# Two-layer transformer with windowed, differential and latent attention and gated recurrence

A Trainium2 kernel in raw Bass, and a series of changes to it. Each change is traced through the code, then its result is given.

The kernel streams 100 weight panels through two `RAW` slots; the scalar engine rounds each panel into `WH`, the Pool engine writes the remainder into `WL`, and the tensor engine forms each product from three float32r matmuls. Panels alternate between `PG` banks 0-1 and 2-3, and the vector engine evacuates them and raises `evac`. Windowed attention runs in units of a head, the other two in units of a head or head pair and a query block: scores in `PG`, logits and probabilities on the vector engine, exponentials on the scalar engine, transposes and value products in `PX`. SBUF buffers are placed at fixed kilobyte offsets, and many share the same bytes at different times. Counting semaphores such as `panel_done`, `evac`, `v_copied` and `m_ready` order the engines against one another, and dependent instructions within the scalar and vector engines.

## The inputs

The reference program's inputs, by name, type and shape:

~~~text
x: float32 [1, 512, 1024]
attn_pre_g: float32 [1, 1024]
w_in: float32 [1, 1024, 2304]
swa_sinks: float32 [1, 8]
swa_out_g: float32 [1, 512]
diff_lq1: float32 [1, 64]
diff_lk1: float32 [1, 64]
diff_lq2: float32 [1, 64]
diff_lk2: float32 [1, 64]
diff_subln_g: float32 [1, 128]
w_out: float32 [1, 1024, 1024]
attn_post_g: float32 [1, 1024]
ffn_pre_g: float32 [1, 1024]
w_up: float32 [1, 1024, 8192]
conv_w: float32 [1, 3, 8192]
conv_b: float32 [1, 8192]
w_down: float32 [1, 4096, 1024]
ffn_post_g: float32 [1, 1024]
norm_gain_2: float32 [1, 1024]
w_in_2: float32 [1, 1024, 6856]
b_merge_2: float32 [1, 2048]
kv_norm_gain_2: float32 [1, 128]
w_uk_2: float32 [1, 16, 128, 64]
w_uv_2: float32 [1, 16, 128, 64]
idx_ln_gain_2: float32 [1, 64]
idx_ln_bias_2: float32 [1, 64]
w_attn_proj_2: float32 [1, 1024, 1024]
conv_w_2: float32 [1, 4, 1024]
conv_b_2: float32 [1, 1024]
w_rg_a_2: float32 [1, 16, 64, 64]
b_rg_a_2: float32 [1, 1024]
w_rg_x_2: float32 [1, 16, 64, 64]
b_rg_x_2: float32 [1, 1024]
lru_lambda_2: float32 [1, 1024]
w_rnn_proj_2: float32 [1, 1024, 1024]
w_out_2: float32 [1, 1024, 1024]
final_norm_gain_2: float32 [1024]
~~~

## The kernel

This version passes the check below. Parts that the changes do not touch are left out, as marked.

~~~python
from contextlib import ExitStack
import concourse.bass as bass
from concourse import mybir
F32 = mybir.dt.float32
F32R = mybir.dt.float32r
I32 = mybir.dt.int32
ALU = mybir.AluOpType
ACT = mybir.ActivationFunctionType
AX_X = mybir.AxisListType.X
P = 128
S = 512
D = 1024
DC = D // P
NB = S // P
HD = 64
SWA_PAIRS = 4
DIFF_HEADS = 4
MLA_HEADS = 16
IDX_HEADS = 8
TOPK = 128
EPS = 1e-6
SCALE = HD ** -0.5
FAR = 1e30
LAMBDA_INIT = 0.2
SLOPES_1 = sorted([2.0 ** -(i + 1) for i in range(8)] + [2.0 ** -(0.5 * (2 * i + 1)) for i in range(4)], reverse=True)
SLOPES_2 = [2.0 ** (-8.0 * (i + 1) / MLA_HEADS) for i in range(MLA_HEADS)]
STAGES = [("in1", 8), ("in1v", 1), ("out1", 4), ("up0", 8), ("up1", 8), ("dn0", 4), ("up2", 8), ("dn1", 4),
          ("up3", 8), ("dn2", 4), ("dn3", 4), ("in2a", 7), ("xr", 4), ("rg", 8), ("wr", 4),
          ("ga", 4), ("mga", 4), ("ap", 4), ("out2", 4)]
FIRST, NPANELS = {}, 0
# ... lines 31 to 33 left out
COLS, NCOLS = {}, 0
# ... lines 35 to 41 left out
    def __init__(self, sem):
        self.sem, self.n = sem, 0
    def __call__(self, ins):
        ins.then_inc(self.sem, 1)
        self.n = self.n + 1
def build(nc, panels, xT, cols_in, lamv_in, wi_in, rgw_in, uk_in, uv_in, outT):
    spill = nc.dram_tensor("x2_spill", (P, DC, S), F32, kind="Internal").ap()
    with ExitStack() as ctx:
        KB = 1024
# ... lines 51 to 59 left out
        def sem(name):
            return ctx.enter_context(nc.semaphore(name))
        XT = at("XT", [P, DC, S], 0)
        XH = at("XH", [P, DC, S], 16, F32R)
        XL = at("XL", [P, DC, S], 32, F32R)
        WH = at("WH", [P, 2, DC, 256], 48, F32R)
        WL = at("WL", [P, 2, DC, 256], 64, F32R)
        RAW = at("RAW", [P, 2, DC * 256], 80)
        PROJ = at("PROJ", [P, 18, S], 96)
        VA = at("VA", [P, NB, P], 132)
        VB = at("VB", [P, DIFF_HEADS, NB, P], 134)
        MIX = at("MIX", [P, DC, S], 142)
        SQ1 = at("SQ1", [P, DC, S], 142)
        DS4 = at("DS4", [P, NB, 256], 158)
        PSW = at("PSW", [P, 3, NB, 256], 162)
        PD = [at(f"PD{k}", [P, 2, S], 162 + 4 * k) for k in range(3)]
        PTW = [at(f"PTW{k}", [P, NB, 256], kb) for k, kb in enumerate((186, 124))]
        PTD = at("PTD", [P, 2, NB, S], 174)
        MR = at("MR", [P, S], 194)
        DH = at("DH", [P, 2, S], 190)
        MSQ = at("MSQ", [P, DC, S], 96)
        Y1 = at("Y1", [P, DC, S], 142)
        SQY = at("SQY", [P, DC, S], 96)
        AH = at("AH", [P, 2, DC, S], 96, F32R)
        AL = at("AL", [P, 2, DC, S], 128, F32R)
        FA = at("FA", [P, DC, S], 160)
        U = at("U", [P, 2, 2, S], 176)
        C = at("C", [P, 2, 2, S], 184)
        Z = at("Z", [P, 2, S], 192)
        SQF = at("SQF", [P, DC, S], 96)
        QT = at("QT", [P, 8, S], 96)
        CKV = at("CKV", [P, 2, S], 112)
        CKT = at("CKT", [P, NB, P], 116)
        XR = at("XR", [P, 8, S], 118)
        GR = at("GR", [P, 8, S], 134)
        RH = at("RH", [P, 8, S], 118, F32R)
        RL = at("RL", [P, 8, S], 134, F32R)
        GA = at("GA", [P, 8, S], 150)
        MGA = [at(f"MGA{k}", [P, 2, S], kb) for k, kb in enumerate((4, 134, 138, 146))]
        OLO = at("OLO", [P, 8, S], 96, F32R)
        QI = at("QI", [P, 4, S], 150)
        QIH = at("QIH", [P, 4, S], 118, F32R)
        QIL = at("QIL", [P, 4, S], 126, F32R)
        KIH = at("KIH", [P, S], 134, F32R)
        KIL = at("KIL", [P, S], 136, F32R)
        CSQ = at("CSQ", [P, 2, S], 158)
        KC = at("KC", [P, S], 162)
        WIH = at("WIH", [P, DC, 8], 164, F32R)
        WIL = at("WIL", [P, DC, 8], 164.25, F32R)
        WIR = at("WIR", [P, DC, 8], 164.5)
        WXT = at("WXT", [P, S], 187)
        MD = at("MD", [P, 1152], 166)
        RLU = at("RLU", [P, 2, S], 191)
        XC = at("XC", [P, 2, 2, S], 171)
        RGT = at("RGT", [P, 4, 2, S], 179)
        M2 = at("M2", [P, 8, S], 171)
        SG = at("SG", [P, 2, S], 191)
        RGW = at("RGW", [P, 2, 8, P], 0)
        UK = at("UK", [P, 8, P], 8)
        UV = at("UV", [P, MLA_HEADS, HD], 12)
        PM = [at(f"PM{k}", [P, 2, S], kb) for k, kb in enumerate((118, 122, 0))]
        PTM = at("PTM", [P, 2, NB, S], 126)
        OL = at("OL", [P, 2, S], 142)
        SGA = at("SGA", [P, 2, S], 146)
        QLH = at("QLH", [P, 2, S], 187, F32R)
        QLL = at("QLL", [P, 2, S], 191, F32R)
        CKH = at("CKH", [P, S], 114, F32R)
        CKL = at("CKL", [P, S], 204, F32R)
        SQ2 = at("SQ2", [P, DC, S], 118)
        COL = at("COL", [P, NCOLS], 196)
        EC = at("EC", [P, S], 198)
        IDN = at("IDN", [P, P], 200)
# ... lines 132 to 134 left out
        R = at("R", [P, S], 201)
        LV = at("LV", [P, 4, HD], 205)
        SM = at("SM", [P, 224], 206)
        PG = ctx.enter_context(nc.psum_tensor("PG", [P, 4, S], F32))
        PX = ctx.enter_context(nc.psum_tensor("PX", [P, 4, S], F32))
        def col(name, k, n=1):
            return COL[:, COLS[name] + k:COLS[name] + k + n] if isinstance(k, int) else \
                COL[:, bass.ds(k + COLS[name], n)]
        SMN = [0]
        def small(n):
            SMN[0] += n
            assert SMN[0] <= 224
            return SM[:, SMN[0] - n:SMN[0]]
        LAM = small(1)
        LDOT = small(2)
        NEG_SP4 = small(8)
        POS_SP4 = small(8)
        HALF_B = small(16)
        SP = small(24)
        SINK8 = small(8)
        SUBLN = small(1)
        EPST = small(1)
        MX = small(4)
        MX3 = small(6)
        NM = small(12)
        DEN = small(12)
        ES = small(4)
        M8 = small(24)
        WX = small(32)
        NM3 = small(6)
        DEN3 = small(6)
        RTL = small(1)
        WORD = small(1)
# ... lines 168 to 184 left out
        def once(name):
            if name not in pe_sig:
                pe_sig[name] = sem(name)
            return pe_sig[name]
# ... lines 189 to 200 left out
        def mla_slot(u):
            return (max(u - 2, 0) // 8 + FIRST["ga"][0]) % 2
        def xT_chunks(k):
            return xT.rearrange("(c p) n -> p c n", p=P)[:, 2 * k:2 * k + 2, :]
        @block.sync
        def _(sp):
            sp.dma_start(COL[:], cols_in).then_inc(loaded_c, 16)
            sp.dma_start(RAW[:, 0, :], panels[0]).then_inc(raw_in[0], 16)
            for k in range(0, 4, 2):
                sp.dma_start(XT[:, 2 * k:2 * k + 2, :], xT_chunks(k)).then_inc(loaded_x[k], 16)
            sp.dma_start(RAW[:, 1, :], panels[1]).then_inc(raw_in[1], 16)
            sp.dma_start(LV[:], lamv_in).then_inc(loaded_lam, 16)
# ... lines 213 to 229 left out
            def lo(s, value):
                pool.wait_ge(w_hi, value)
                pool.tensor_tensor(WL[:, s].rearrange("p a b -> p (a b)"), RAW[:, s, :],
                                   WH[:, s].rearrange("p a b -> p (a b)").bitcast(F32), ALU.subtract)\
                    .then_inc(w_lo, 1)
# ... lines 235 to 255 left out
        def _(pe):
            def one_panel(p, s, xh=XH, xl=XL, ready=None):
                pe.wait_ge(w_lo, p + 1)
                if not (isinstance(p, int) and p < 2):
                    pe.wait_ge(evac, p - 1)
                order = [(m, c) for m in range(2) for c in range(DC)]
                if ready is not None:
                    order = [(m, c) for c in range(DC) for m in range(2)]
                for m, c in order:
                    if ready is not None and m == 0:
                        pe.wait_ge(ready[0], ready[1] + c + 1)
                    ms = slice(m * P, (m + 1) * P)
                    o = PG[:, 2 * s + m, :]
                    pe.matmul(o, WH[:, s, c, ms], xh[:, c, :], start=(c == 0), stop=False)
                    pe.matmul(o, WH[:, s, c, ms], xl[:, c, :], start=False, stop=False)
                    mm = pe.matmul(o, WL[:, s, c, ms], xh[:, c, :], start=False, stop=(c == DC - 1))
                mm.then_inc(panel_done, 1)
            def panel_piece(p, piece):
# ... lines 274 to 282 left out
                if piece == 7:
                    mm.then_inc(panel_done, 1)
            def gemm(name, xh=XH, xl=XL, ready=None, after={}):
                p0, _ = FIRST[name]
                peeled = 1 + max([-1, *after, 0 if ready else -1, 1 if p0 == 0 else -1])
                for k in range(peeled):
                    one_panel(p0 + k, (p0 + k) % 2, xh, xl, ready if k == 0 else None)
                    if k in after:
                        after[k]()
                pairs(pe, name, lambda p, k, b, i: one_panel(p, (p0 + peeled + b) % 2, xh, xl), peeled)
            def mean_square(name, parts, bank=1):
                for k, (signal, value, tile) in enumerate(parts):
                    pe.wait_ge(signal, value)
                    mm = pe.matmul(PX[:, bank, :], O1024[:], tile, start=(k == 0), stop=(k == len(parts) - 1))
                mm.then_inc(once(name + "_sum"), 1)
            def gemm_sums(name, norm, src, xh=XH, xl=XL, ready=None):
                gemm(name, xh, xl, ready)
                acc, sq = once(norm + "_acc"), once(norm + "_sq")
                mean_square(norm, [(acc, 1, src[:, 0, :]), (acc, 1, src[:, 1, :]), (sq, 4, src[:, 6, :]), (sq, 4, src[:, 7, :])])
            def gemm_norm(name, norm, src, ready, more={}):
                acc = once(norm + "_acc")
                gemm(name, ready=(once(ready), 0),
                     after={0: lambda: mean_square(norm, [(acc, 1, src[:, 0, :]), (acc, 1, src[:, 1, :])]), **more})
            pe.wait_ge(consts, 3)
            gemm_norm("in1", "n1", SQ1, "x1_split")
            def turn_values(t, bank):
                tile = 5 if t == 0 else 13 + t
                for b in range(NB):
                    mm = pe.transpose(PX[:, bank, b * P:(b + 1) * P], PROJ[:, tile, b * P:(b + 1) * P], IDN[:])
                mm.then_inc(once("v_turned"), 1)
            pe.wait_ge(evac, FIRST["in1v"][0])
            for t in range(3):
                if t >= 2:
                    pe.wait_ge(once("v_copied"), t - 1)
                turn_values(t, t % 2)
            def swa_scores(h):
                g, j = divmod(h, SWA_PAIRS)
                rows = slice(g * HD, (g + 1) * HD)
                if h >= 2:
                    pe.wait_ge(once("swa_logits"), h - 1)
                s = h % 2
                for qb in range(NB):
                    q = PROJ[rows, j, qb * P:(qb + 1) * P]
                    o = PG[:, 2 * s + qb // 2, (qb % 2) * 256:(qb % 2) * 256 + 256]
                    if qb == 0:
                        pe.matmul(o[:, 0:P], q, PROJ[rows, 4, 0:P], start=True, stop=True)
                        mm = pe.matmul(o[:, P:], q, PROJ[rows, 4, 0:P], start=True, stop=True)
                    else:
                        mm = pe.matmul(o, q, PROJ[rows, 4, (qb - 1) * P:(qb + 1) * P], start=True, stop=True)
                mm.then_inc(once("swa_s"), 1)
            def swa_turn(h):
# ... lines 334 to 336 left out
                else:
                    pe.wait_ge(once("v_copied"), 3)
                for kb in range(NB):
                    o = PX[:, kb // 2, (kb % 2) * 256:(kb % 2) * 256 + 256]
# ... lines 341 to 349 left out
                    pe.wait_ge(once("swa_out"), h - 1)
                for kb in range(NB):
                    n = 256 if kb < NB - 1 else P
                    mm = pe.matmul(PX[rows, 2 + h % 2, kb * P:kb * P + n], VA[:, kb, rows], PTW[h % 2][:, kb, 0:n],
                                   start=(kb == 0), stop=(kb == NB - 1), skip_group_check=True)
                mm.then_inc(once("swa_pv"), 1)
            swa_scores(0)
            swa_scores(1)
            for h in range(8):
                if h + 2 < 8:
                    swa_scores(h + 2)
                swa_turn(h)
                if h >= 1:
                    swa_pv(h - 1)
            swa_pv(7)
            def unit_turn(pre, src, u, qb, maps):
                pe.wait_ge(once(pre + "_probs"), u + 1)
                if u >= 1:
                    pe.wait_ge(once(pre + "_copied"), u)
                for m in range(maps):
                    for kb in range(qb + 1):
                        mm = pe.transpose(PX[:, m, kb * P:(kb + 1) * P], src[u % 3][:, m, kb * P:(kb + 1) * P], IDN[:])
                mm.then_inc(once(pre + "_turned"), 1)
# ... lines 373 to 390 left out
            def diff_pv(h):
                pe.wait_ge(once("diff_copied"), NB * h + NB)
                if h == 2:
                    pe.wait_ge(once("v_copied"), 5)
                if h >= 1:
                    pe.wait_ge(once("diff_out"), h)
# ... lines 397 to 403 left out
            for u in range(16):
# ... lines 405 to 412 left out
                if u in (9, 10):
                    pe.wait_ge(evac, FIRST["out1"][0])
                    if u == 10:
                        pe.wait_ge(once("v_copied"), 4)
                    turn_values(u - 6, 3)
                if qb == 2:
# ... lines 419 to 441 left out
            def kv_sums():
                pe.wait_ge(evac, FIRST["in2a"][0] + 1)
                pe.matmul(PX[:, 3, :], O128[:], CKV[:, 1, :], start=True, stop=True).then_inc(once("ln_mean"), 1)
                pe.wait_ge(once("kv_sq"), 1)
                pe.matmul(PX[:, 1, :], O128[:], CSQ[:, 0, :], start=True, stop=True).then_inc(once("kv_sum"), 1)
            def ln_sums():
                pe.wait_ge(once("ln_sq"), 1)
                pe.matmul(PX[:, 2, :], O128[:], CSQ[:, 1, :], start=True, stop=True).then_inc(once("ln_sum"), 1)
# ... lines 450 to 483 left out
                    pe.matmul(PX[:, m, :], RGW[:, 0, 2 * t + m, :], XC[:, t % 2, m, :], start=True, stop=True)
                    mm = pe.matmul(PX[:, 2 + m, :], RGW[:, 1, 2 * t + m, :], XC[:, t % 2, m, :], start=True, stop=True)
                mm.then_inc(once("rg_proj"), 1)
                one_panel(p0 + 2 * t, p0 % 2)
                one_panel(p0 + 2 * t + 1, (p0 + 1) % 2)
            gemm("wr", RH, RL, ready=(once("rg_lo"), 0))
            one_panel(FIRST["ga"][0], 0)
            def filler(u):
                k, piece = divmod(u, 8)
                if piece == 0 and k >= 1:
                    pe.wait_ge(once("mla_logits"), u + 2)
                panel_piece(FIRST["ga"][0] + 1 + k, piece)
            def qlat(g):
                for m in range(2):
                    rows = slice(m * HD, (m + 1) * HD)
                    mm = pe.matmul(PX[:, 2 + m, :], UK[rows, g, :], QT[rows, g, :], start=True, stop=True)
                mm.then_inc(once("mla_ql"), 1)
            def mla_scores(u):
                g, qb = divmod(u, NB)
                pe.wait_ge(once("mla_qsplit"), g + 1)
                if u >= 1:
                    pe.wait_ge(once("mla_logits"), u)
                if u % 8 == 2 and u > 2:
                    pe.wait_ge(evac, FIRST["ga"][0] + 1 + u // 8)
                n = (qb + 1) * P
                for m in range(2):
                    o = PG[:, 2 * mla_slot(u) + m, 0:n]
                    qh, ql = (q[:, m, qb * P:(qb + 1) * P] for q in (QLH, QLL))
                    pe.matmul(o, qh, CKH[:, 0:n], start=True, stop=False)
                    pe.matmul(o, qh, CKL[:, 0:n], start=False, stop=False)
                    mm = pe.matmul(o, ql, CKH[:, 0:n], start=False, stop=True)
                mm.then_inc(once("mla_s"), 1)
            def mla_y(g):
                pe.wait_ge(once("mla_ol"), g + 1)
                for m in range(2):
                    mm = pe.matmul(PX[m * HD:(m + 1) * HD, 2, :], UV[:, 2 * g + m, :], OL[:, m, :],
                                   start=True, stop=True)
                mm.then_inc(once("mla_yp"), 1)
            pe.wait_ge(once("rg_ti"), 4)
            pe.wait_ge(once("ck_lo"), 1)
            qlat(0)
            pe.wait_ge(evac, FIRST["ga"][0] + 1)
            mla_scores(0)
            mla_scores(1)
            for u in range(32):
                g, qb = divmod(u, NB)
                if u + 2 < 32 and qb != 2:
                    mla_scores(u + 2)
                unit_turn("mla", PM, u, qb, 2)
                filler(u)
                if u + 2 < 32 and qb == 2:
                    mla_scores(u + 2)
                if qb == 0 and g >= 1:
                    mla_y(g - 1)
                if qb == 1 and g < 7:
                    if g >= 1:
                        pe.wait_ge(once("mla_y"), g)
                    qlat(g + 1)
                if qb == NB - 1:
                    pe.wait_ge(once("mla_copied"), u + 1)
                    if g < 7:
                        pe.wait_ge(once("mla_qsplit"), g + 2)
                    else:
                        pe.wait_ge(once("mla_y"), 7)
                    for m in range(2):
                        for kb in range(NB):
# ... lines 550 to 558 left out
        def _(act):
            step_ = Count(act_step)
            def hi(p, s, turn):
                act.wait_ge(raw_in[s], turn * 16 + 16)
                act.activation(WH[:, s].rearrange("p a b -> p (a b)"), RAW[:, s, :], ACT.Copy).then_inc(w_hi, 1)
            def hi_ahead(p, p0b):
                s = p0b % 2
                act.wait_ge(panel_done, p + 1)
                if isinstance(p, int):
                    if p + 2 < NPANELS:
                        hi(p + 2, s, (p + 2) // 2)
                else:
                    raise AssertionError
            def hi_stage(name, skip=0):
                p0, n = FIRST[name]
                q0 = p0 + skip
                with act.Fori(0, (n - skip) // 2) as i:
                    for b in range(2):
                        act.wait_ge(panel_done, i * 2 + (q0 + b + 1))
                        hi(None, (q0 + b) % 2, i + (q0 + b + 2) // 2)
                if (n - skip) % 2:
                    hi_ahead(p0 + n - 1, p0 + n - 1)
            def hi_squares(name, norm, dst, src):
                p0 = FIRST[name][0]
                for k in range(4):
                    hi_ahead(p0 + k, p0 + k)
                    if k == 3:
                        act.activation(ES[:, 0:1], EPST, ACT.Ln)
                    act.wait_ge(evac, p0 + k + 1)
                    act.activation(dst[:, 2 * k:2 * k + 2, :], src[:, 2 * k:2 * k + 2, :], ACT.Square)\
                        .then_inc(once(norm + "_sq"), 1)
            def factor(name, dst, bank=1, count=1):
                act.wait_ge(once(name + "_sum"), count)
                step_(act.activation(dst, PX[:, bank, :], ACT.Ln, bias=EPST))
                act.wait_ge(act_step, step_.n)
                act.activation(dst, dst, ACT.Exp, scale=-0.5).then_inc(once(name + "_r"), 1)
            def squares(name, dst, src):
                for k in range(4):
                    act.activation(dst[:, 2 * k:2 * k + 2, :], src[:, 2 * k:2 * k + 2, :], ACT.Square)\
                        .then_inc(once(name + "_sq"), 1)
            def split(name, ready, src, cname=None, dst=XH):
                for c in range(DC):
                    if ready is not None:
                        act.wait_ge(once(ready), c + 1)
                    if cname is None:
                        act.activation(dst[:, c, :], src[:, c, :], ACT.Copy).then_inc(once(name), 1)
                    else:
                        act.activation(dst[:, c, :], src[:, c, :], ACT.Copy, scale=col(cname, c)).then_inc(once(name), 1)
            for k in (1, 3):
                act.dma_start(XT[:, 2 * k:2 * k + 2, :], xT_chunks(k)).then_inc(loaded_x[k], 16)
            hi(0, 0, 0)
            act.wait_ge(loaded_c, 16)
            for k in range(4):
                act.wait_ge(loaded_x[k], 16)
                for c in (2 * k, 2 * k + 1):
                    act.activation(XH[:, c, :], XT[:, c, :], ACT.Copy, scale=col("attn_pre", c)).then_inc(once("x1_hi"), 1)
            hi(1, 1, 0)
            squares("n1", SQ1, XT)
# ... lines 617 to 622 left out
            hi_stage("in1")
            def copy_values(t, bank):
                act.wait_ge(once("v_turned"), t + 1)
                dst = VA[:].rearrange("p a b -> p (a b)") if t == 0 else VB[:, t - 1].rearrange("p a b -> p (a b)")
                act.activation(dst, PX[:, bank, :], ACT.Copy).then_inc(once("v_copied"), 1)
            for t in range(3):
                copy_values(t, t % 2)
# ... lines 630 to 651 left out
            def unit_exp(pre, buf, u, qb):
                n = (qb + 1) * P
                act.wait_ge(once(pre + "_negmax"), u + 1)
                s = u % 3
                for m in range(2):
                    ins = act.activation(buf[s][:, m, 0:n], buf[s][:, m, 0:n], ACT.Exp,
                                         bias=NM3[:, 2 * s + m:2 * s + m + 1], scale=SCALE,
                                         accum_out=DEN3[:, 2 * s + m:2 * s + m + 1])
                ins.then_inc(once(pre + "_exp"), 1)
            def unit_copy(pre, dst, u, qb, maps):
                act.wait_ge(once(pre + "_turned"), u + 1)
                for m in range(maps):
                    ins = act.activation(dst(m, qb), PX[:, m, 0:(qb + 1) * P].rearrange("p (a b) -> p a b", b=P), ACT.Copy)
                ins.then_inc(once(pre + "_copied"), 1)
            def diff_dst(h):
                return lambda m, qb: PTD[:, h % 2, 0:qb + 1, qb * P:(qb + 1) * P]
            def mix_square(k):
                if k >= 1:
                    act.wait_ge(once("diff_out"), k)
                for c in range(4) if k == 0 else [3 + k]:
                    act.activation(MSQ[:, c, :], MIX[:, c, :], ACT.Square).then_inc(once("mix_sq"), 1)
            def mix_hi(k):
                for c in range(4) if k == 0 else [3 + k]:
                    act.wait_ge(once("mix_y"), c + 1)
                    act.activation(XH[:, c, :], MIX[:, c, :], ACT.Copy).then_inc(once("mix_hi"), 1)
            unit_exp("diff", PD, 0, 0)
            for u in range(16):
                h, qb = divmod(u, NB)
                if u + 1 < 16:
                    unit_exp("diff", PD, u + 1, (u + 1) % NB)
                if h >= 2 and qb == 0:
                    act.wait_ge(once("diff_pv"), h - 1)
                unit_copy("diff", diff_dst(h), u, qb, 1)
                if u == 8:
                    hi_ahead(FIRST["in1v"][0], FIRST["in1v"][0])
                if u in (9, 10):
                    copy_values(u - 6, 3)
                if u == 9:
                    mix_hi(0)
                if h >= 2 and qb == 1:
                    mix_hi(h - 1)
                if qb == 3:
                    factor("mix", MR[:], 1, h + 1)
                if qb == 1:
                    if h == 0:
                        act.wait_ge(once("swa_out"), 8)
                    mix_square(h)
            mix_hi(3)
            mix_square(4)
            factor("mix", MR[:], 1, 5)
            mix_hi(4)
            hi_squares("out1", "n2", SQY, Y1)
            factor("n2", R[:])
            split("x2_hi", "x2_new", XT, "ffn_pre")
            squares("n3", SQY, XT)
            factor("n3", R[:])
# ... lines 708 to 720 left out
                def tanh(n, b):
                    act.wait_ge(once("inner"), n)
                    act.activation(Z[:, b, :], Z[:, b, :], ACT.Tanh, scale=0.7978845608028654).then_inc(once("tanh"), 1)
# ... lines 724 to 749 left out
            act.dma_start(WIR[:], wi_in).then_inc(loaded_wi, 16)
            act.dma_start(spill, XT[:]).then_inc(spilled, 16)
            squares("n5", SQF, XT)
            factor("n5", R[:])
# ... lines 754 to 795 left out
            def y_hi(t):
                act.wait_ge(once("rg_y"), t + 1)
                act.activation(RH[:, 2 * t:2 * t + 2, :], RGT[:, 1], ACT.Copy).then_inc(once("rg_hi"), 1)
# ... lines 799 to 840 left out
            for t in range(4):
                for m in range(2):
                    ins = act.activation(GA[:, 2 * t + m, :], GA[:, 2 * t + m, :], ACT.Sigmoid, bias=col("b_merge", 8 + 2 * t + m))
                ins.then_inc(once("mr_sg"), 1)
                hi_ahead(p0 + t, p0 + t)
            def tanh_ga(k):
                act.wait_ge(evac, FIRST["ga"][0] + k + 1)
                act.activation(SGA[:], GA[:, 2 * k:2 * k + 2, :], ACT.Tanh, scale=0.5).then_inc(once("sig_ga"), 1)
            hi_ahead(FIRST["ga"][0], 0)
            tanh_ga(0)
            def ql_hi(g):
                act.wait_ge(once("mla_ql"), g + 1)
                if g >= 1:
                    act.wait_ge(once("mla_s"), 4 * g)
                act.activation(QLH[:], PX[:, 2:4, :], ACT.Copy).then_inc(once("mla_qh"), 1)
            ql_hi(0)
            unit_exp("mla", PM, 0, 0)
            for u in range(32):
                g, qb = divmod(u, NB)
                if qb == 2 and g < 7:
                    ql_hi(g + 1)
                if u + 1 < 32:
                    unit_exp("mla", PM, u + 1, (u + 1) % NB)
# ... lines 864 to 870 left out
            hi_ahead(FIRST["mga"][0], FIRST["mga"][0])
            act.wait_ge(once("mla_y"), 8)
            split("o_hi", None, GA, None, RH)
            p0 = FIRST["mga"][0]
            for t in range(4):
                if t >= 1:
                    hi_ahead(p0 + t, p0 + t)
                act.wait_ge(evac, p0 + t + 1)
                for m in range(2):
                    ins = act.activation(MGA[t][:, m, :], MGA[t][:, m, :], ACT.Sigmoid, bias=col("b_merge", 2 * t + m))
                ins.then_inc(once("ma_sg"), 1)
            hi_stage("ap")
            act.wait_ge(evac, FIRST["out2"][0])
            act.dma_start(XT[:], spill).then_inc(reloaded, 16)
            split("m_hi", "m_ready", M2)
            hi_squares("out2", "n6", GA, M2)
            factor("n6", R[:])
        @block.vector
        def _(dve):
            step_ = Count(dve_step)
            def link(ins):
                step_(ins)
                dve.wait_ge(dve_step, step_.n)
            def add_pairs(name, sq, last):
                for k in range(1, last + 1):
                    dve.wait_ge(once(name + "_sq"), k + 1)
                    ins = dve.tensor_tensor(sq[:, 0:2, :], sq[:, 0:2, :], sq[:, 2 * k:2 * k + 2, :], ALU.add)
                    if k < last:
                        link(ins)
                ins.then_inc(once(name + "_acc"), 1)
            def split(name, hi_name, src, cname=None, dh=XH, dl=XL):
                for c in range(DC):
                    dve.wait_ge(once(hi_name), c + 1)
                    if cname is None:
                        ins = dve.tensor_tensor(dl[:, c, :], src[:, c, :], dh[:, c, :].bitcast(F32), ALU.subtract)
                    else:
                        ins = dve.scalar_tensor_tensor(out=dl[:, c, :], in0=src[:, c, :], scalar=col(cname, c),
                                                       in1=dh[:, c, :].bitcast(F32), op0=ALU.mult, op1=ALU.subtract)
                    ins.then_inc(once(name), 1)
            def psum_of(p0b):
                s = p0b % 2
                return PG[:, 2 * s:2 * s + 2, :]
# ... lines 913 to 919 left out
            def evac_stage(name, out, p0=None):
                p0, n = FIRST[name]
                def step(p, k, b, i):
                    dve.wait_ge(panel_done, p + 1)
                    out(k, psum_of(p0 + b), b).then_inc(evac, 1)
                pairs(dve, name, step)
            def two(buf, k, off=0):
                if isinstance(k, int):
                    return buf[:, 2 * k + off:2 * k + off + 2, :]
                return buf[:, bass.ds(k * 2 + off, 2), :]
            def rr():
                return R[:].rearrange("p (a n) -> p a n", a=1).broadcast_to([P, 2, S])
# ... lines 932 to 967 left out
            def swa_logits(h):
# ... lines 969 to 972 left out
                dve.scalar_tensor_tensor(out=PSW[:, s].rearrange("p a b -> p (a b)"), in0=DS4[:].rearrange("p a b -> p (a b)"),
                                         scalar=-SLOPES_1[h] / SCALE,
                                         in1=PG[:, 2 * slot:2 * slot + 2, :].rearrange("p a b -> p (a b)"),
                                         op0=ALU.mult, op1=ALU.add).then_inc(once("swa_logits"), 1)
                dve.wait_ge(once("swa_logits"), h + 1)
                link(dve.tensor_reduce(MX, PSW[:, s], AX_X, ALU.max))
                dve.tensor_scalar(NM[:, 4 * s:4 * s + 4], MX, SINK8[:, h:h + 1], -SCALE, ALU.max, ALU.mult)\
                    .then_inc(once("swa_negmax"), 1)
            def swa_probs(h):
                s = h % 3
                den = DEN[:, 4 * s:4 * s + 4]
                dve.wait_ge(once("swa_exp"), h + 1)
                dve.tensor_tensor(den, den, ES, ALU.add).then_inc(once("swa_den"), 1)
                dve.wait_ge(once("swa_den"), h + 1)
                link(dve.reciprocal(den, den))
# ... lines 988 to 1043 left out
            def mix_scale(k):
                dve.wait_ge(once("mix_r"), k + 1)
                for c in range(4) if k == 0 else [3 + k]:
                    dve.scalar_tensor_tensor(out=MIX[:, c, :], in0=MIX[:, c, :],
                                             scalar=col("swa_out", c) if k == 0 else SUBLN,
                                             in1=MR[:], op0=ALU.mult, op1=ALU.mult).then_inc(once("mix_y"), 1)
            def mix_lo(k):
                for c in range(4) if k == 0 else [3 + k]:
                    dve.wait_ge(once("mix_hi"), c + 1)
                    dve.tensor_tensor(XL[:, c, :], MIX[:, c, :], XH[:, c, :].bitcast(F32), ALU.subtract)\
                        .then_inc(once("mix_split"), 1)
            def diff_out(h):
                dve.wait_ge(once("diff_pv"), h + 1)
                dve.tensor_copy(MIX[:, 4 + h, :], PX[:, 2, :]).then_inc(once("diff_out"), 1)
# ... lines 1058 to 1060 left out
            for u in range(16):
# ... lines 1062 to 1069 left out
                if u == 8:
                    dve.wait_ge(panel_done, FIRST["in1v"][0] + 1)
                    dve.tensor_tensor(two(PROJ, 8), psum_of(FIRST["in1v"][0]), rr(), ALU.mult).then_inc(evac, 1)
                if u == 9:
                    mix_lo(0)
# ... lines 1075 to 1101 left out
            def up(q):
                p0 = FIRST[f"up{q}"][0]
                def one(buf, c):
                    return buf[:, q % 2, c, :] if isinstance(c, int) else \
                        buf[:, q % 2, bass.ds(c, 1), :].rearrange("p a n -> p (a n)")
# ... lines 1107 to 1112 left out
                def a_lo(c, n, b):
                    dve.wait_ge(once("a_hi"), n)
                    dve.tensor_tensor(one(AL, c), Z[:, b, :], one(AH, c).bitcast(F32), ALU.subtract)\
                        .then_inc(once("a_lo"), 1)
                def panel(i, b, first):
# ... lines 1118 to 1136 left out
                    dve.scalar_tensor_tensor(out=Z[:, b, :], in0=Z[:, b, :], scalar=1.0, in1=C[:, b, 0, :],
                                             op0=ALU.add, op1=ALU.mult).then_inc(once("inner"), 1)
                    if not first:
                        a_lo(c - 1, n, 1 - b)
# ... lines 1141 to 1163 left out
            for t in range(7):
# ... lines 1165 to 1168 left out
                dst = CKV[:] if t == 0 else two(QI, t - 1) if t < 3 else two(QT, t - 3)
                dve.tensor_tensor(dst, psum_of(p0 + t), rr(), ALU.mult).then_inc(evac, 1)
                if t == 2:
                    dve.wait_ge(once("wx_ready"), 1)
# ... lines 1173 to 1176 left out
                    dve.scalar_tensor_tensor(out=KC[:], in0=PX[:, 3, :], scalar=-1.0, in1=CKV[:, 1, :],
                                             op0=ALU.mult, op1=ALU.add).then_inc(once("ln_x"), 1)
                    dve.wait_ge(once("kv_r"), 1)
                    dve.scalar_tensor_tensor(out=CKV[:, 0, :], in0=CKV[:, 0, :], scalar=col("kv_norm", 0), in1=CSQ[:, 0, :],
                                             op0=ALU.mult, op1=ALU.mult).then_inc(once("kv_done"), 1)
                if t == 4:
                    dve.wait_ge(once("ln_r"), 1)
                    dve.wait_ge(once("ln_x"), 1)
                    link(dve.scalar_tensor_tensor(out=KC[:], in0=KC[:], scalar=col("ln_g", 0), in1=CSQ[:, 1, :],
                                                  op0=ALU.mult, op1=ALU.mult))
                    dve.tensor_scalar(CKV[:, 1, :], KC[:], col("ln_b", 0), None, ALU.add).then_inc(once("ki_done"), 1)
                    dve.wait_ge(once("qi_hi"), 1)
                    dve.wait_ge(evac, p0 + 3)
# ... lines 1190 to 1197 left out
            OFF = {1: 0, 2: 256, 3: 640}
            for u in range(24):
# ... lines 1200 to 1205 left out
                dve.scalar_tensor_tensor(out=acc, in0=RLU[:, u % 2, 0:n], scalar=WX[:, 8 * qb + j:8 * qb + j + 1],
                                         in1=acc, op0=ALU.mult, op1=ALU.add).then_inc(once("idx_acc"), 1)
                dve.wait_ge(once("idx_acc"), u + 1)
            def settled():
                dve.wait_ge(dve_step, step_.n)
                dve.memset(WORD, 0.0)
# ... lines 1212 to 1233 left out
            for t in range(4):
                dve.wait_ge(panel_done, p0 + t + 1)
                dve.tensor_tensor(two(XR, t), psum_of(p0 + t), rr(), ALU.mult).then_inc(evac, 1)
                if t == 2:
                    rg_conv(0)
# ... lines 1239 to 1242 left out
            def rg_y(t):
                tt = slice(2 * t, 2 * t + 2)
                dve.scalar_tensor_tensor(out=i_, in0=XR[:, tt, :], scalar=0.5, in1=GR[:, tt, :],
                                         op0=ALU.mult, op1=ALU.mult).then_inc(once("rg_y"), 1)
            def rg_lo(t):
                tt = slice(2 * t, 2 * t + 2)
                dve.wait_ge(once("rg_hi"), t + 1)
                dve.tensor_tensor(RL[:, tt, :], i_, RH[:, tt, :].bitcast(F32), ALU.subtract).then_inc(once("rg_lo"), 2)
            def mr_out(t):
                dve.wait_ge(panel_done, p0 + 2 * t + 2)
                dve.tensor_tensor(two(GA, t), psum_of(p0 + 1), rr(), ALU.mult).then_inc(evac, 1)
            for t in range(4):
                tt = slice(2 * t, 2 * t + 2)
# ... lines 1256 to 1276 left out
                dve.wait_ge(panel_done, p0 + 2 * t + 1)
                dve.tensor_tensor(two(GR, t), psum_of(p0), rr(), ALU.mult).then_inc(evac, 1)
                for m in range(2):
                    step_(dve.tensor_tensor_scan(out=XR[:, 2 * t + m, :], data0=a_[:, m, :], data1=i_[:, m, :],
# ... lines 1281 to 1290 left out
            for t in range(4):
                dve.wait_ge(panel_done, p0 + t + 1)
                dve.wait_ge(once("mr_sg"), t + 1)
                dve.tensor_tensor(two(M2, t), psum_of(p0 + t), two(GA, t), ALU.mult).then_inc(evac, 1)
            link(dve.tensor_scalar(MD[:], MD[:], -3.2e38, FAR, ALU.is_ge, ALU.mult))
            for qb in (1, 2, 3):
                w = MD[:, OFF[qb]:OFF[qb] + (qb + 1) * P]
                dve.tensor_tensor(w, w, EC[:, (3 - qb) * P:], ALU.add).then_inc(once("md_done"), 1)
            dve.wait_ge(once("md_done"), 3)
            def ga_out(k):
                p = FIRST["ga"][0] + k
                dve.wait_ge(panel_done, p + 1)
                dve.tensor_tensor(two(GA, k), psum_of(p), rr(), ALU.mult).then_inc(evac, 1)
            def silu_ga(k):
                dve.wait_ge(once("sig_ga"), k + 1)
                dve.wait_ge(evac, FIRST["ga"][0] + k + 1)
                dve.scalar_tensor_tensor(out=two(GA, k), in0=SGA[:], scalar=1.0, in1=two(GA, k),
                                         op0=ALU.add, op1=ALU.mult).then_inc(once("silu_ga"), 1)
            ga_out(0)
            silu_ga(0)
            def mla_logits(u):
                g, qb = divmod(u, NB)
                dist = EC[:, 3 * P:] if qb == 0 else MD[:, OFF[qb]:OFF[qb] + (qb + 1) * P]
                unit_logits("mla", PM, u, qb, dist, SLOPES_2[2 * g:2 * g + 2], mla_slot(u))
            def mla_probs(u, qb):
                s, n = u % 3, (qb + 1) * P
                den = DEN3[:, 2 * s:2 * s + 2]
                dve.wait_ge(once("mla_exp"), u + 1)
                link(dve.reciprocal(den, den))
                for m in range(2):
                    ins = dve.tensor_scalar(PM[s][:, m, 0:n], PM[s][:, m, 0:n], den[:, m:m + 1], None, ALU.mult)
                ins.then_inc(once("mla_probs"), 1)
            def mla_gate(g):
                dve.wait_ge(once("mla_yp"), g + 1)
                dve.wait_ge(once("silu_ga"), g // 2 + 1)
                dve.scalar_tensor_tensor(out=GA[:, g, :], in0=PX[:, 2, :], scalar=0.5, in1=GA[:, g, :],
                                         op0=ALU.mult, op1=ALU.mult).then_inc(once("mla_y"), 1)
            def ql_lo(g):
                dve.wait_ge(once("mla_qh"), g + 1)
                dve.tensor_tensor(QLL[:], PX[:, 2:4, :], QLH[:].bitcast(F32), ALU.subtract).then_inc(once("mla_qsplit"), 1)
            def mla_ol(g):
                dve.wait_ge(once("mla_pv"), g + 1)
                dve.tensor_copy(OL[:], PX[:, 2:4, :]).then_inc(once("mla_ol"), 1)
            ql_lo(0)
            mla_logits(0)
            mla_logits(1)
            mla_probs(0, 0)
            for u in range(32):
                g, qb = divmod(u, NB)
                if u % 8 == 0 and u >= 8:
                    ga_out(u // 8)
                if g >= 1 and qb == 0:
                    mla_ol(g - 1)
                if g >= 1 and qb == 1:
                    mla_gate(g - 1)
                if u + 2 < 32 and qb != 2:
                    mla_logits(u + 2)
                if u + 1 < 32:
                    mla_probs(u + 1, (u + 1) % NB)
                if qb == 2 and g < 7:
                    ql_lo(g + 1)
                    mla_logits(u + 2)
                if u % 8 == 2 and u >= 8:
                    silu_ga(u // 8)
            mla_ol(7)
            mla_gate(7)
            split("o_split", "o_hi", GA, None, RH, OLO)
            p0 = FIRST["mga"][0]
            for t in range(4):
                dve.wait_ge(panel_done, p0 + t + 1)
                dve.tensor_tensor(MGA[t][:], psum_of(p0 + t), rr(), ALU.mult).then_inc(evac, 1)
            p0 = FIRST["ap"][0]
            for t in range(4):
                dve.wait_ge(panel_done, p0 + t + 1)
                dve.wait_ge(once("ma_sg"), t + 1)
                dve.tensor_tensor(SG[:], psum_of(p0 + t), MGA[t][:], ALU.mult).then_inc(evac, 1)
                dve.wait_ge(evac, p0 + t + 1)
                link(dve.tensor_tensor(two(M2, t), two(M2, t), SG[:], ALU.add))
                dve.tensor_copy(RTL, RTL).then_inc(once("m_ready"), 2)
            split("m_split", "m_hi", M2)
            p0 = FIRST["out2"][0]
            dve.wait_ge(once("m_split"), 8)
            dve.wait_ge(reloaded, 16)
            evac_sums("out2", "n6", GA, lambda k, ps, b: dve.tensor_tensor(two(M2, k), ps, two(XT, k), ALU.add))
            dve.wait_ge(once("n6_r"), 1)
            for c in range(DC):
                dve.scalar_tensor_tensor(out=SQ2[:, c, :], in0=M2[:, c, :], scalar=col("final", c), in1=R[:],
                                         op0=ALU.mult, op1=ALU.mult).then_inc(once("out_ready"), 1)
def kernel(**inputs):
# ... lines 1380 to 1384 left out
    def panel(w):
        n = w.shape[1] // 256
        return w.reshape(8, 128, n, 256).transpose(2, 1, 0, 3).reshape(n, 128, 2048)
# ... lines 1388 to 1395 left out
    def inter(x, y):
        x, y = panel(x), panel(y)
        return np.stack([x, y], 1).reshape(2 * x.shape[0], 128, 2048)
# ... lines 1399 to 1405 left out
    def cols(v):
        return v.reshape(-1, 128).T
# ... lines 1408 to 1430 left out
    args = [nc.dram_tensor(k, v.shape, mybir.dt.from_np(v.dtype), kind="ExternalInput").ap() for k, v in arrays.items()]
    args.append(nc.dram_tensor("outT", (1024, 512), F32, kind="ExternalOutput").ap())
# ... lines 1433 to 1436 left out
~~~

## The check

Each version is built for the chip and then run in the instruction-level simulator with its race detector on. The run must end, and the outputs must be finite and agree with the reference within bounds. A version can fail by a data race (a PSUM bank conflict among them), a semaphore race, a deadlock, NaN or inf, wrong values, a read of memory that it has not written, or a refusal by the build. The simulator fills memory that was never written with NaN and refuses most reads of bytes that still belong to an earlier tile.

## Change 1, to the kernel above

~~~diff
--- before.py
+++ after.py
@@ -310,11 +310,6 @@
                 for b in range(NB):
                     mm = pe.transpose(PX[:, bank, b * P:(b + 1) * P], PROJ[:, tile, b * P:(b + 1) * P], IDN[:])
                 mm.then_inc(once("v_turned"), 1)
-            pe.wait_ge(evac, FIRST["in1v"][0])
-            for t in range(3):
-                if t >= 2:
-                    pe.wait_ge(once("v_copied"), t - 1)
-                turn_values(t, t % 2)
             def swa_scores(h):
                 g, j = divmod(h, SWA_PAIRS)
                 rows = slice(g * HD, (g + 1) * HD)
@@ -353,8 +348,14 @@
                     mm = pe.matmul(PX[rows, 2 + h % 2, kb * P:kb * P + n], VA[:, kb, rows], PTW[h % 2][:, kb, 0:n],
                                    start=(kb == 0), stop=(kb == NB - 1), skip_group_check=True)
                 mm.then_inc(once("swa_pv"), 1)
+            pe.wait_ge(evac, FIRST["in1v"][0] - 1)
             swa_scores(0)
+            pe.wait_ge(evac, FIRST["in1v"][0])
             swa_scores(1)
+            for t in range(3):
+                if t >= 2:
+                    pe.wait_ge(once("v_copied"), t - 1)
+                turn_values(t, t % 2)
             for h in range(8):
                 if h + 2 < 8:
                     swa_scores(h + 2)
@@ -487,7 +488,6 @@
                 one_panel(p0 + 2 * t, p0 % 2)
                 one_panel(p0 + 2 * t + 1, (p0 + 1) % 2)
             gemm("wr", RH, RL, ready=(once("rg_lo"), 0))
-            one_panel(FIRST["ga"][0], 0)
             def filler(u):
                 k, piece = divmod(u, 8)
                 if piece == 0 and k >= 1:
@@ -522,6 +522,7 @@
             pe.wait_ge(once("rg_ti"), 4)
             pe.wait_ge(once("ck_lo"), 1)
             qlat(0)
+            one_panel(FIRST["ga"][0], FIRST["ga"][0] % 2)
             pe.wait_ge(evac, FIRST["ga"][0] + 1)
             mla_scores(0)
             mla_scores(1)
@@ -530,15 +531,15 @@
                 if u + 2 < 32 and qb != 2:
                     mla_scores(u + 2)
                 unit_turn("mla", PM, u, qb, 2)
+                if qb == 1 and g < 7:
+                    if g >= 1:
+                        pe.wait_ge(once("mla_y"), g)
+                    qlat(g + 1)
                 filler(u)
                 if u + 2 < 32 and qb == 2:
                     mla_scores(u + 2)
                 if qb == 0 and g >= 1:
                     mla_y(g - 1)
-                if qb == 1 and g < 7:
-                    if g >= 1:
-                        pe.wait_ge(once("mla_y"), g)
-                    qlat(g + 1)
                 if qb == NB - 1:
                     pe.wait_ge(once("mla_copied"), u + 1)
                     if g < 7:
@@ -596,8 +597,8 @@
                 for k in range(4):
                     act.activation(dst[:, 2 * k:2 * k + 2, :], src[:, 2 * k:2 * k + 2, :], ACT.Square)\
                         .then_inc(once(name + "_sq"), 1)
-            def split(name, ready, src, cname=None, dst=XH):
-                for c in range(DC):
+            def split(name, ready, src, cname=None, dst=XH, tiles=range(DC)):
+                for c in tiles:
                     if ready is not None:
                         act.wait_ge(once(ready), c + 1)
                     if cname is None:
@@ -846,14 +847,14 @@
             def tanh_ga(k):
                 act.wait_ge(evac, FIRST["ga"][0] + k + 1)
                 act.activation(SGA[:], GA[:, 2 * k:2 * k + 2, :], ACT.Tanh, scale=0.5).then_inc(once("sig_ga"), 1)
-            hi_ahead(FIRST["ga"][0], 0)
-            tanh_ga(0)
             def ql_hi(g):
                 act.wait_ge(once("mla_ql"), g + 1)
                 if g >= 1:
                     act.wait_ge(once("mla_s"), 4 * g)
                 act.activation(QLH[:], PX[:, 2:4, :], ACT.Copy).then_inc(once("mla_qh"), 1)
             ql_hi(0)
+            hi_ahead(FIRST["ga"][0], FIRST["ga"][0])
+            tanh_ga(0)
             unit_exp("mla", PM, 0, 0)
             for u in range(32):
                 g, qb = divmod(u, NB)
@@ -879,10 +880,12 @@
                 for m in range(2):
                     ins = act.activation(MGA[t][:, m, :], MGA[t][:, m, :], ACT.Sigmoid, bias=col("b_merge", 2 * t + m))
                 ins.then_inc(once("ma_sg"), 1)
-            hi_stage("ap")
-            act.wait_ge(evac, FIRST["out2"][0])
-            act.dma_start(XT[:], spill).then_inc(reloaded, 16)
-            split("m_hi", "m_ready", M2)
+            p0 = FIRST["ap"][0]
+            for t in range(4):
+                hi_ahead(p0 + t, p0 + t)
+                split("m_hi", "m_ready", M2, tiles=(2 * t, 2 * t + 1))
+                if t == 0:
+                    act.dma_start(XT[:], spill).then_inc(reloaded, 16)
             hi_squares("out2", "n6", GA, M2)
             factor("n6", R[:])
         @block.vector
@@ -898,8 +901,8 @@
                     if k < last:
                         link(ins)
                 ins.then_inc(once(name + "_acc"), 1)
-            def split(name, hi_name, src, cname=None, dh=XH, dl=XL):
-                for c in range(DC):
+            def split(name, hi_name, src, cname=None, dh=XH, dl=XL, tiles=range(DC)):
+                for c in tiles:
                     dve.wait_ge(once(hi_name), c + 1)
                     if cname is None:
                         ins = dve.tensor_tensor(dl[:, c, :], src[:, c, :], dh[:, c, :].bitcast(F32), ALU.subtract)
@@ -1306,8 +1309,6 @@
                 dve.wait_ge(evac, FIRST["ga"][0] + k + 1)
                 dve.scalar_tensor_tensor(out=two(GA, k), in0=SGA[:], scalar=1.0, in1=two(GA, k),
                                          op0=ALU.add, op1=ALU.mult).then_inc(once("silu_ga"), 1)
-            ga_out(0)
-            silu_ga(0)
             def mla_logits(u):
                 g, qb = divmod(u, NB)
                 dist = EC[:, 3 * P:] if qb == 0 else MD[:, OFF[qb]:OFF[qb] + (qb + 1) * P]
@@ -1332,7 +1333,9 @@
                 dve.wait_ge(once("mla_pv"), g + 1)
                 dve.tensor_copy(OL[:], PX[:, 2:4, :]).then_inc(once("mla_ol"), 1)
             ql_lo(0)
+            ga_out(0)
             mla_logits(0)
+            silu_ga(0)
             mla_logits(1)
             mla_probs(0, 0)
             for u in range(32):
~~~

The change reorders value transposes, attention scores, the first `ga` panel and `qlat` across engines, and interleaves `m_hi` splits and the `XT` reload with the `ap` panels. Two things are to be checked: whether `swa_scores(0)` touches only `PG` banks and `PROJ` tiles covered by its lower `evac` threshold, and whether every access to buffers overlapping `XT` has finished when the `spill` reload is issued.

`swa_scores(0)` has `j = 0` and `s = 0`: it reads `PROJ` tiles 0 and 4 and writes `PG` banks 0 and 1. `FIRST["in1v"][0]` is 8, so its threshold is 7, reached once panels 0 to 6 are evacuated. At two tiles a panel, tiles 0 and 4 come from panels 0 and 2. Banks 0 and 1 serve even panels, and 6 is the last even one in `in1`. Panel 7, in banks 2 and 3, matters first to `swa_scores(1)` and the value tiles, behind 8.

`XT` spans kilobytes 0 to 16, shared with `RGW`, `UK`, `UV`, `PM2` and `MGA0`. The reload follows `hi_ahead(92)`, hence `panel_done` at 93. The Trainium skill's TensorE page says matmuls complete in program order, so the `RGW`, `UK` and `PM2` reads are over. `UV` is covered by `act.wait_ge(once("mla_y"), 8)`.

`MGA0` is last read by the `SG` multiply at `t = 0`. The vector engine waits for it on `evac`, adds, then raises `m_ready` to 2, which tile 1's split awaits on the queue issuing the reload. Nothing there is still in use. No circle forms around the moved panel 84 either: `qlat(0)`, `ql_hi(0)` and `ql_lo(0)` precede every wait on it in their queues.

Verdict: it passes the check.

Result: the version passed the check.

## Change 2, on top of change 1

~~~diff
--- before.py
+++ after.py
@@ -1348,10 +1348,11 @@
                     mla_gate(g - 1)
                 if u + 2 < 32 and qb != 2:
                     mla_logits(u + 2)
+                if qb == 2 and g < 7:
+                    ql_lo(g + 1)
                 if u + 1 < 32:
                     mla_probs(u + 1, (u + 1) % NB)
                 if qb == 2 and g < 7:
-                    ql_lo(g + 1)
                     mla_logits(u + 2)
                 if u % 8 == 2 and u >= 8:
                     silu_ga(u // 8)
@@ -1366,11 +1367,14 @@
             for t in range(4):
                 dve.wait_ge(panel_done, p0 + t + 1)
                 dve.wait_ge(once("ma_sg"), t + 1)
+                if t >= 1:
+                    dve.wait_ge(once("m_ready"), 2 * t)
                 dve.tensor_tensor(SG[:], psum_of(p0 + t), MGA[t][:], ALU.mult).then_inc(evac, 1)
                 dve.wait_ge(evac, p0 + t + 1)
-                link(dve.tensor_tensor(two(M2, t), two(M2, t), SG[:], ALU.add))
-                dve.tensor_copy(RTL, RTL).then_inc(once("m_ready"), 2)
-            split("m_split", "m_hi", M2)
+                dve.tensor_tensor(two(M2, t), two(M2, t), SG[:], ALU.add).then_inc(once("m_ready"), 2)
+                if t >= 1:
+                    split("m_split", "m_hi", M2, tiles=(2 * t - 2, 2 * t - 1))
+            split("m_split", "m_hi", M2, tiles=(6, 7))
             p0 = FIRST["out2"][0]
             dve.wait_ge(once("m_split"), 8)
             dve.wait_ge(reloaded, 16)
~~~

The change runs `ql_lo` before `mla_probs`, signals `m_ready` from the `M2` add itself, and interleaves the `m_split` pieces with the `ap` evacuations. Two things are to be checked: whether `ql_lo(g + 1)` can get `mla_qh` without needing the `mla_probs` call now behind it, and whether `m_ready` orders each `M2` add before its readers and the next `SG` write.

Take `u = 4g + 2`. `ql_lo(g + 1)` waits for `mla_qh` at `g + 2`, raised by `ql_hi(g + 1)`, which heads the scalar engine's iteration `u` and needs `mla_ql` at `g + 2` and `mla_s` at `4g + 4`. The tensor engine issues both `mla_scores(u + 1)` and `qlat(g + 1)` in iteration `u - 1`. There `unit_turn` needs `mla_probs` at `u`, and `qlat` needs `mla_y` at `g`, from `mla_gate(g - 1)` in the vector engine's iteration `u - 1`. By then `mla_probs(0)` to `mla_probs(u)` have been issued, a count of `u + 1`. The call now behind `ql_lo` is `mla_probs(u + 1)`, which none of this awaits.

Each `M2` add raises `m_ready` by 2 on its own completion, giving `2t + 2` after trip `t`. The scalar split of tiles `2t` and `2t + 1` waits for `2t + 1` and `2t + 2`, so it follows add `t`. The vector split waits for `m_hi` of those tiles and inherits that order. The next `SG` write waits for `m_ready` at `2t` in its own trip, which is the preceding add's completion and thus its read of `SG`.

Verdict: it passes the check.

Result: the version passed the check.

## Change 3, on top of change 2

~~~diff
--- before.py
+++ after.py
@@ -1367,8 +1367,6 @@
             for t in range(4):
                 dve.wait_ge(panel_done, p0 + t + 1)
                 dve.wait_ge(once("ma_sg"), t + 1)
-                if t >= 1:
-                    dve.wait_ge(once("m_ready"), 2 * t)
                 dve.tensor_tensor(SG[:], psum_of(p0 + t), MGA[t][:], ALU.mult).then_inc(evac, 1)
                 dve.wait_ge(evac, p0 + t + 1)
                 dve.tensor_tensor(two(M2, t), two(M2, t), SG[:], ALU.add).then_inc(once("m_ready"), 2)
~~~

The change removes the vector engine's wait on `m_ready` ahead of each `SG` write after the first in the `ap` loop. Two things are to be checked: whether each `SG` write stays ordered after the preceding `M2` add's read of `SG`, and whether the `m_split` pieces read `M2` only after the adds that wrote those tiles have completed.

`SG` is one buffer, written in every trip by `dve.tensor_tensor(SG[:], psum_of(p0 + t), MGA[t][:], ALU.mult)` and read by the `M2` add after it. In trip 0 the wait for `evac` at 93 orders that add behind the write, and the add itself raises only `m_ready`, to 2. Trip 1 then waits for `panel_done` at 94 and `ma_sg` at 2. Panel 93 asks the tensor engine for `evac` at 92, and `ma_sg` comes from the sigmoid of `MGA[1]`. Neither depends on the add of trip 0, and trip 0 has no split that would wait on `m_hi`. The vector engine's knowledge of itself therefore ends at the first `SG` write when the second is issued.

The `M2` side stays ordered: the scalar split waits for `m_ready`, and the vector split waits for `m_hi`.

Program order does not stand in for the missing wait. The Trainium skill's VectorE page says its drain between instructions is no data-visibility fence. The `SG` write at `t = 1` thus races with the preceding add's read of `SG`.

Verdict: it fails with a data race.

Result: the version failed with a data race.

~~~text
RaceCondition: Single-core race (core 0)
WRITE(SG_109) without proper synchronization with prior op READ(SG_109) which is DVE instruction #1224, but this WRITE is only synchronized with DVE instructions through #1223.
Prior Instruction I-8883 : DVE TensorTensor out=[dt.float32@M2_108_set:[[4096, 128], [1, 1024]]] in=[dt.float32@M2_108_set:[[4096, 128], [1, 1024]], dt.float32@SG_109_set:[[1024, 128], [1, 1024]]] op=AluOpType.add  update:S[m_ready]+=2
Current Instruction I-8886 : DVE TensorTensor wait:S[ma_sg]>=2 out=[dt.float32@SG_109_set:[[1024, 128], [1, 1024]]] in=[dt.float32@PG_set+1024:[[2048, 128], [1, 1024]], dt.float32@MGA1_89_set:[[1024, 128], [1, 1024]]] op=AluOpType.mult  update:S[evac]++1
~~~

## Change 4, on top of change 2

~~~diff
--- before.py
+++ after.py
@@ -310,6 +310,11 @@
                 for b in range(NB):
                     mm = pe.transpose(PX[:, bank, b * P:(b + 1) * P], PROJ[:, tile, b * P:(b + 1) * P], IDN[:])
                 mm.then_inc(once("v_turned"), 1)
+            pe.wait_ge(evac, FIRST["in1v"][0])
+            for t in range(3):
+                if t >= 2:
+                    pe.wait_ge(once("v_copied"), t - 1)
+                turn_values(t, t % 2)
             def swa_scores(h):
                 g, j = divmod(h, SWA_PAIRS)
                 rows = slice(g * HD, (g + 1) * HD)
@@ -348,14 +353,8 @@
                     mm = pe.matmul(PX[rows, 2 + h % 2, kb * P:kb * P + n], VA[:, kb, rows], PTW[h % 2][:, kb, 0:n],
                                    start=(kb == 0), stop=(kb == NB - 1), skip_group_check=True)
                 mm.then_inc(once("swa_pv"), 1)
-            pe.wait_ge(evac, FIRST["in1v"][0] - 1)
             swa_scores(0)
-            pe.wait_ge(evac, FIRST["in1v"][0])
             swa_scores(1)
-            for t in range(3):
-                if t >= 2:
-                    pe.wait_ge(once("v_copied"), t - 1)
-                turn_values(t, t % 2)
             for h in range(8):
                 if h + 2 < 8:
                     swa_scores(h + 2)
~~~

The change moves the three `turn_values` calls back ahead of `swa_scores(0)` and `swa_scores(1)`, behind a single `evac` wait. Two things are to be checked: whether that one `evac` wait covers the `PROJ` tiles and `PG` banks both score calls use, and whether the `v_copied` waits keep `turn_values` and `swa_turn(0)` from overwriting `PX` banks before `copy_values` reads them.

`FIRST["in1v"][0]` is 8, so `pe.wait_ge(evac, FIRST["in1v"][0])` passes when panels 0 to 7 are evacuated: at two tiles each, `PROJ` tiles 0 to 15, with `PG` banks 0-1 last used by panel 6 and 2-3 by panel 7. `swa_scores(0)` reads tiles 0 and 4 into banks 0 and 1; `swa_scores(1)` reads tiles 1 and 4 into banks 2 and 3. Both follow the wait on the same queue, so all their tiles are filled and all four banks are drained.

`turn_values` takes tiles 5, 14 and 15 into `PX` banks 0, 1 and 0, raising `v_turned` to 1, 2 and 3. Among these calls bank 0 is reused at `t = 2`, behind `v_copied` at 1, which `copy_values(0, 0)` raises on completing its read. That copy needs `v_turned` at 1, already issued, so no circle forms. `swa_turn(0)` writes banks 0 and 1 through `PX[:, kb // 2, ...]`, behind `pe.wait_ge(once("v_copied"), 3)`. Three increments mean all three copies are complete, so neither bank is overwritten early.

Verdict: it passes the check.

Result: the version passed the check.
